# Two-layer transformer trunk with differential and dilated attention, gating and embeddings

A Trainium2 kernel in Tile, and a series of changes to it. Each change is traced through the code, then its result is given.

The kernel runs two layers over 512 tokens of width 1024, and each layer works through twelve weight chunks named in `SEQ`, with products taken as high and low `F32R` parts. `Plan` turns positions into a call order, and the proxies of `Machine` only log the operations that those calls make. `schedule` groups the PE operations of one call into a node, derives edges from overlapping tile regions and from a per-bank "sums" key, and emits an order in which a node follows all of its predecessors. `replay` then issues that order, and the framework adds the semaphores. Operands live in SBUF tiles such as `XY`, `RING`, `FR` and `ST`, and the eight PSUM banks are split into two for the units and six handed out in turn by `bank()`.

## The inputs

The reference program's inputs, by name, type and shape:

~~~text
x: float32 [1, 512, 1024]
p: float32 [2, 1, 512, 256]
attn_norm_gain: float32 [2, 1024]
w_in: float32 [2, 1024, 4096]
w_out: float32 [2, 1024, 1024]
lambda_q1: float32 [2, 64]
lambda_k1: float32 [2, 64]
lambda_q2: float32 [2, 64]
lambda_k2: float32 [2, 64]
subln_gain: float32 [2, 128]
ple_norm_gain: float32 [2, 1024]
w_ple_gate: float32 [2, 1024, 1024]
w_ple: float32 [2, 256, 1024]
final_norm_gain: float32 [1024]
~~~

## The kernel

This version passes the check below.

~~~python
import bisect
import math
import numpy as np
import concourse.bass as bass
from concourse import mybir
from concourse.masks import make_identity
F32 = mybir.dt.float32
F32R = mybir.dt.float32r
AF = mybir.ActivationFunctionType
OP = mybir.AluOpType
PSUM = bass.MemoryType.PSUM
DRAM = bass.MemoryType.DRAM
D = 1024
S = 512
DEPTH = 2
HD = 64
PLE = 256
T = S // 128
KB = D // 128
ROPE_THETA = 500000.0
ROPE_DIM = 16
NEG = -1.0e30
EPS = 1e-6
SUB_EPS = 1e-5
QOFF = [0, 128, 384, 768]
UNITS = 48
def const_tables():
    half = ROPE_DIM // 2
    inv = np.power(np.float32(ROPE_THETA),
                   -np.arange(half, dtype=np.float32) * np.float32(2.0 / ROPE_DIM)).astype(np.float32)
    ang = (np.arange(S, dtype=np.float32)[:, None] * inv[None, :]).astype(np.float32)
    cos, sin = np.cos(ang).T, np.sin(ang).T
    c = np.ones((128, S), np.float32)
    s = np.zeros((128, S), np.float32)
    for h in (0, 64):
        c[h:h + half] = cos
        c[h + half:h + ROPE_DIM] = cos
        s[h:h + half] = -sin
        s[h + half:h + ROPE_DIM] = sin
    r = np.arange(128)[:, None]
    k = np.arange(512)[None, :]
    dist = 384 + r - k
    mult = (((dist >= 0) & (dist <= 128)).astype(np.int64) + ((dist >= 0) & (dist % 4 == 0))
            + ((dist >= 0) & (dist % 16 == 0)))
    ma = np.where(mult > 0, 8.0 * np.log(np.maximum(mult, 1)), NEG).astype(np.float32)
    md = np.where(dist >= 0, 0.0, NEG).astype(np.float32)
    return np.ascontiguousarray(np.stack([c, s, ma, md], axis=1))
class Plan:
    def __init__(self):
        self.pieces, self.items = [], []
    def pe(self, t, us, f, *a):
        self.pieces.append((t, len(self.pieces), us, f, a))
    def at(self, t, us, f, *a):
        self.items.append((t, us, f, a))
    def run(self, machine):
        clock, places, times, todo = 0.0, [], [], []
        for t, n, us, f, a in sorted(self.pieces, key=lambda x: x[:2]):
            todo.append((clock, 0, n, f, a))
            places.append(t)
            clock += us
            times.append(clock)
        for n, (t, us, f, a) in enumerate(self.items):
            i = bisect.bisect_right(places, t)
            todo.append(((times[i - 1] if i else 6.0 * t) + us, 1, n, f, a))
        for _, _, _, f, a in sorted(todo, key=lambda x: x[:3]):
            machine.call += 1
            f(*a)
class Machine:
    def __init__(self, nc):
        self.log, self.call = [], 0
        self.eng = {"PE": nc.tensor, "ACT": nc.scalar, "DVE": nc.vector, "POOL": nc.gpsimd, "SP": nc.sync}
    def proxy(self, e):
        return Proxy(self, e)
    @staticmethod
    def region(ap):
        shape = ap.tensor.shape
        row = 1
        for n in shape[1:]:
            row *= n
        pat = list(ap.ap)
        p0, off = divmod(ap.offset, row)
        if pat[0][0] == row:
            np_ = pat[0][1]
            free = pat[1:]
        else:
            np_, free = 128, pat
            return (0, 4), ((1 << row) - 1)
        if not free or free[-1][0] not in (0, 1):
            free = free + [(1, 1)]
        runs = [off]
        for st, n in free[:-1]:
            if st:
                runs = [r + st * i for r in runs for i in range(n)]
        n = free[-1][1] if free[-1][0] else 1
        m = 0
        for r in runs:
            m |= ((1 << n) - 1) << r
        return (p0 // 32, (p0 + np_ + 31) // 32), m
    def add(self, e, op, args, kw):
        outs = [args[0]] + ([kw["accum_out"]] if kw.get("accum_out") is not None else [])
        ins = [a for a in list(args[1:]) + [v for k, v in kw.items() if k != "accum_out"]
               if hasattr(a, "ap") and hasattr(a, "offset")]
        self.log.append((e, op, args, kw, outs, ins, self.call))
    @staticmethod
    def cost(e, op, args, kw):
        o = args[0]
        n = 1
        for x in o.shape[1:]:
            n *= x
        aps = [a for a in args[1:] if hasattr(a, "ap")]
        acc = kw.get("accum_out") is not None
        if e == "PE":
            if op == "transpose":
                return 0.109, 0.32
            return (n + 32) / 2400.0, n / 2400.0 + 0.24
        if op == "dma_start":
            return 0.45, (0.45, 4 * n * o.shape[0])
        if e == "ACT":
            by_row = any(hasattr(kw.get(k), "ap") for k in ("scale", "bias"))
            t = 0.18 + 0.00084 * n + (0.19 if acc else 0.0) + (0.1 if by_row else 0.0)
        elif e == "DVE":
            two = sum(a.space != PSUM and a.free_size() == n for a in aps) >= 2
            if n <= 8:
                t = 0.45 if op == "scalar_tensor_tensor" else 0.2
            elif op == "scalar_tensor_tensor" and two:
                t = 0.35 + 0.0014 * n
            elif two:
                t = 0.25 + 0.0015 * n
            else:
                t = 0.15 + 0.00106 * n + (0.08 if acc else 0.0)
        else:
            t = 0.6 if n <= 1 else 1.0 if n <= 8 else 0.1 + 0.0026 * n
        return t, t + 0.08
    def accesses(self, x):
        e, op, args, kw, outs, ins, call = x
        todo = []
        for aps, w in ((ins, False), (outs, True)):
            for a in aps:
                if a.space == DRAM and not a.name.startswith("hsave"):
                    continue
                if a.space == DRAM:
                    n = 1
                    for k in a.shape:
                        n *= k
                    key, (q0, q1), m = "hsave", (0, 1), ((1 << n // 512) - 1) << (a.offset // 512)
                else:
                    (q0, q1), m = self.region(a)
                    key = a.name
                for q in range(q0, q1):
                    todo.append(((key, q), m, w))
        if e == "PE":
            todo.append(((outs[0].name, "sums"), 1, True))
        return todo
    def schedule(self):
        log = self.log
        nodes, at_call = [], {}
        for i, x in enumerate(log):
            k = x[6] if x[0] == "PE" else None
            if k is not None and k in at_call:
                nodes[at_call[k]].append(i)
            else:
                if k is not None:
                    at_call[k] = len(nodes)
                nodes.append([i])
        N = len(nodes)
        eng = [log[n[0]][0] for n in nodes]
        busy, done = [0.0] * N, [None] * N
        for i, n in enumerate(nodes):
            for j in n:
                b, d = self.cost(*log[j][:4])
                done[i] = d if isinstance(d, tuple) else busy[i] + d
                busy[i] += b
        preds, seen = [None] * N, {}
        for i, n in enumerate(nodes):
            dep = set()
            for j in n:
                todo = self.accesses(log[j])
                for k, m, w in todo:
                    for p, mp, wp in seen.get(k, ()):
                        if (w or wp) and mp & m:
                            dep.add(p)
                for k, m, w in todo:
                    lst = seen.setdefault(k, [])
                    if w:
                        lst[:] = [(p, mp & ~m, wp) for p, mp, wp in lst if mp & ~m]
                    lst.append((i, m, w))
            dep.discard(i)
            preds[i] = sorted(dep)
        succ = [[] for _ in range(N)]
        for i, ps in enumerate(preds):
            for p in ps:
                succ[p].append(i)
        clock, want = START, [None] * N
        for i in range(N):
            if eng[i] == "PE":
                want[i] = clock
                clock += busy[i]
        end = clock + 10.0
        def lag(i):
            c = done[i]
            return c[0] + 2.0 + c[1] / 200e3 if isinstance(c, tuple) else c
        for i in range(N - 1, -1, -1):
            w = want[i] if want[i] is not None else end
            for s in succ[i]:
                w = min(w, want[s] - lag(i) - (MARGIN if eng[s] == "PE" and eng[i] != "PE" else 0.0))
            want[i] = w
        left = [len(p) for p in preds]
        ready_at = [0.0] * N
        free = dict.fromkeys(self.eng, 0.0)
        dma, landed = 0.0, []
        waiting = {e: [] for e in self.eng}
        for i in range(N):
            if not left[i]:
                waiting[eng[i]].append(i)
        order = []
        for _ in range(N):
            best = None
            for e, lst in waiting.items():
                if not lst:
                    continue
                t = max(free[e], min(ready_at[i] for i in lst))
                if best is None or t < best[0]:
                    best = (t, e)
            t, e = best
            i = min((i for i in waiting[e] if ready_at[i] <= t + 1e-9), key=lambda i: (want[i], i))
            waiting[e].remove(i)
            order.append((t, len(order), i))
            free[e] = t + busy[i]
            if isinstance(done[i], tuple):
                t = max([t] + landed[-8:-7])
                free[e] = t + busy[i]
                dma = max(dma, t + 1.4) + done[i][1] / 230e3
                fin = dma + 0.6
                landed.append(fin)
            else:
                fin = t + done[i]
            for s in succ[i]:
                if eng[s] == "PE":
                    r = t + busy[i] if e == "PE" else fin + MARGIN
                else:
                    r = fin
                ready_at[s] = max(ready_at[s], r)
                left[s] -= 1
                if not left[s]:
                    waiting[eng[s]].append(s)
        self.model = (max(free.values()), order, nodes, eng, busy, preds)
        return [j for _, _, i in order for j in nodes[i]]
    def replay(self):
        for i in self.schedule():
            e, op, args, kw = self.log[i][:4]
            getattr(self.eng[e], op)(*args, **kw)
class Proxy:
    def __init__(self, machine, e):
        self.machine, self.e = machine, e
    def __getattr__(self, op):
        def call(*args, **kw):
            self.machine.add(self.e, op, args, kw)
        return call
START = 8.0
MARGIN = 1.5
SEQ = ["vd", "d0", "d1", "va", "a0", "a1", "gd", "ga", "o0", "o1", "p0", "p1"]
QD = [7.6, 8.6, 9.6, 10.6, 11.6, 12.6, 13.6, 14.6]
QA = [19.6, 20.6, 21.6, 22.6, 23.6, 24.6, 25.6, 26.6]
LT, LP, LO = 1.5, 2.15, 1.3
PASSES = ((0, 0), (0, 1), (1, 0))
TO = [0, 512, 896, 1152]
def trunk(tc, x, p, w_in, w_out, w_gate, w_ple, final_gain, tables, xt, gt, lams, sub, out):
    nc = tc.nc
    x2 = x.rearrange("b s d -> (b s) d")
    out2 = out.rearrange("b s d -> (b s) d")
    M = Machine(nc)
    ACT, DVE, POOL, SPQ, PE = (M.proxy(e) for e in ("ACT", "DVE", "POOL", "SP", "PE"))
    mm = PE.matmul
    with tc.tile_pool(name="sb", bufs=1) as sb, tc.tile_pool(name="ps", bufs=1, space=PSUM) as psp, \
            tc.tile_pool(name="dr", bufs=1, space=DRAM) as drp:
        XY = [sb.tile([128, 16 * 512], F32R, name=f"xy{i}") for i in range(2)]
        NPAIR = 5
        RING = sb.tile([128, NPAIR, 2, 2, 512], F32R, name="ring")
        NSTG = 3
        STG = sb.tile([128, NSTG, 2, 512], F32, name="stg")
        QK = sb.tile([128, 2, 6, 512], F32R, name="qk")
        NT = sb.tile([128, 3, 512], F32R, name="nt")
        FR = sb.tile([128, 12 * 512], F32, name="fr")
        PT = sb.tile([128, 2, 1280], F32R, name="pt")
        OF = sb.tile([128, 8, 512], F32, name="of")
        MISC = sb.tile([128, 3, 512], F32, name="misc")
        CT = sb.tile([128, 4, 512], F32, name="ct")
        CR = sb.tile([128, 3, 512], F32, name="cr")
        GT = sb.tile([128, DEPTH * 2 * KB], F32, name="gt")
        IDT = sb.tile([128, 128], F32, name="idt")
        ST = sb.tile([128, 192], F32, name="st")
        hsave = drp.tile([D, S], F32, name="hsave")
        BANK = [psp.tile([128, 512], F32, name=f"b{i}") for i in range(8)]
        C, SN, MA, MD = (CT[:, i, :] for i in range(4))
        NHALF = ST[:, 0:4]
        LAM = [ST[:, 4 + l:5 + l] for l in range(DEPTH)]
        GSUB = [ST[:, 8 + l:9 + l] for l in range(DEPTH)]
        SS = ST[:, 16:32]
        RS = ST[:, 32:36]
        RS0 = ST[:, 136:140]
        VAR = ST[:, 36:40]
        RF = ST[:, 140:144]
        DST = ST[:, 40:56]
        HST = ST[:, 64:128]
        C0, SN0, RB = (CR[:, i, :] for i in range(3))
        FRB = FR.rearrange("p (b n) -> p b n", n=512)
        def HC(kb):
            return FRB[:, kb, :]
        def H(t, h):
            return FRB[:, t + 8 * (1 - h), :]
        XN = H
        SQ = [FRB[:, 8 + i, :] for i in range(2)]
        ACC = FRB[:, 10, :]
        PB = [FR[:, 1280 * i:1280 * (i + 1)] for i in range(3)]
        RT = [[FR[:, 3840 + 1024 * i + 512 * j:3840 + 1024 * i + 512 * (j + 1)] for j in range(2)]
              for i in range(2)]
        def UT(reg, lo, kb):
            return XY[reg][:, (8 * lo + kb) * 512:(8 * lo + kb + 1) * 512]
        def VD(reg, j):
            return XY[reg][:, j * 1024:(j + 1) * 1024].rearrange("p (h s d) -> p h s d", h=4, s=2)
        def VA(reg, j):
            return XY[reg][:, 4096 + j * 1024:4096 + (j + 1) * 1024].rearrange(
                "p (h s d) -> p h s d", h=8, s=2)
        GN = [OF[:, 2 * i:2 * i + 2, :].rearrange("p a n -> p (a n)") for i in range(2)]
        PTF = OF[:, 4:6, :]
        TH = [OF[:, 6 + i, :] for i in range(2)]
        GP = [OF[:, 2 + i, :] for i in range(2)]
        PLT = [PT[:, i, 0:1024].rearrange("p (k n) -> p k n", k=2) for i in range(2)]
        plan = Plan()
        at, pe = plan.at, plan.pe
        nbank = [0]
        NWARM = 14
        def bank():
            nbank[0] += 1
            return BANK[2 + (nbank[0] - 1) % 6]
        def move(dst, src):
            SPQ.dma_start(dst.bitcast(F32), src.bitcast(F32))
        loads = []
        def add_pair(t, us, src, hi, lo, eng):
            loads.append((t, us, src, hi, lo, eng))
        def stage(n):
            return OF[:, 4:6, :] if n == NSTG else STG[:, (n - (n > NSTG)) % NSTG]
        def emit_loads():
            order = sorted(range(len(loads)), key=lambda i: loads[i][:2])
            for n, i in enumerate(order):
                t, us, src, hi, lo, eng = loads[i]
                st = stage(n)
                def load(st=st, src=src):
                    SPQ.dma_start(st, src)
                def high(st=st, hi=hi):
                    ACT.activation(hi, st, AF.Copy)
                def low(k, st=st, hi=hi, lo=lo, eng=eng):
                    eng[k].tensor_sub(lo[:, k], st[:, k], hi[:, k])
                if n <= NSTG:
                    at(-10, 54.05 + 0.1 * n, load)
                else:
                    prev = loads[order[n - NSTG - (n < 2 * NSTG + 1)]]
                    at(prev[0], prev[1] + 3.5, load)
                at(t, us, high)
                for k in range(2):
                    at(t, us + 1.0 + 0.5 * k, low, k)
        npair = [0]
        def chunk(s0, src, k0=0):
            slots = {}
            for r in range(4):
                slot = npair[0] % NPAIR
                npair[0] += 1
                row = (r + k0 // 2) % 4
                slots[row] = slot
                if s0 == 0:
                    t, us = -10, 62.0 + 0.05 * r
                    eng = [DVE, POOL]
                else:
                    t, us = (s0 - 1.5, 0.0) if r == 0 else (s0 - 1 + 0.25 * r, 0.1)
                    eng = [POOL, POOL] if r < 3 else [DVE, POOL]
                add_pair(t, us, src[row], RING[:, slot, 0], RING[:, slot, 1], eng)
            def w(lo, kb):
                return RING[:, slots[kb // 2], lo, kb % 2, :]
            return w
        nunit = [0]
        def unit(s, w, ureg, kind, idx, done, k0=0, cols=slice(0, 512), length=1.0):
            o = BANK[nunit[0] % 2][:, cols]
            nunit[0] += 1
            def part(i):
                kb = (i + k0) % KB
                for n, (ul, wl) in enumerate(PASSES):
                    if kind == "tok":
                        a, b = UT(ureg, ul, kb)[:, idx * 128:(idx + 1) * 128], w(wl, kb)[:, cols]
                    else:
                        a, b = w(wl, kb)[:, idx * 128:(idx + 1) * 128], UT(ureg, ul, kb)
                    mm(o, a, b, start=(i == 0 and n == 0), stop=(i == KB - 1 and n == 2))
            for i in range(KB):
                pe(s + length * i / 8, 0.648 * length, part, i)
            done(s + 0.99 * length, o)
        def units_by_rows(s0, w, ureg, dones):
            o = [BANK[0], BANK[1], bank(), bank()]
            def part(r, t):
                for kb in (2 * r, 2 * r + 1):
                    for n, (ul, wl) in enumerate(PASSES):
                        mm(o[t], UT(ureg, ul, kb)[:, t * 128:(t + 1) * 128], w(wl, kb),
                           start=(kb == 0 and n == 0), stop=(kb == KB - 1 and n == 2))
            for r in range(4):
                for t in range(T):
                    pe(s0 + r + 0.25 * t, 1.362, part, r, t)
            for t in range(T):
                dones[t](s0 + 3.2 + 0.25 * t, o[t])
        def split(kb, reg, g):
            gain = GT[:, g * KB + kb:g * KB + kb + 1]
            ACT.activation(UT(reg, 0, kb), HC(kb), AF.Copy, scale=gain)
            DVE.scalar_tensor_tensor(UT(reg, 1, kb), HC(kb), gain, UT(reg, 0, kb), op0=OP.mult, op1=OP.subtract)
        def squares(kb):
            to = SQ[kb % 2] if kb else ACC
            ACT.activation(to, HC(kb), AF.Square)
            if kb:
                POOL.tensor_add(ACC, ACC, to)
        def factors(tt, scale):
            b = {}
            def tr():
                b[0] = bank()
                for t in range(T):
                    PE.transpose(b[0][:, t * 128:(t + 1) * 128], ACC[:, t * 128:(t + 1) * 128], IDT)
            def f():
                DVE.tensor_reduce(VAR, b[0].rearrange("p (t n) -> p t n", n=128), axis=mybir.AxisListType.X, op=OP.add)
                DVE.tensor_scalar(VAR, VAR, scale / D, scale * EPS, op0=OP.mult, op1=OP.add)
                POOL.tensor_tensor(RS, VAR, NHALF, op=OP.pow)
            pe(tt, 0.436, tr)
            at(tt, 0.1, f)
        def spread(tt, rs, rot):
            b = {}
            def tr():
                b[0] = bank()
                for t in range(T):
                    PE.transpose(b[0][:, t * 128:(t + 1) * 128], rs[:, t:t + 1].to_broadcast([128, 128]), IDT)
            def f():
                ACT.activation(RB, b[0], AF.Copy)
                if rot:
                    DVE.tensor_mul(C0, C, b[0])
                    DVE.tensor_mul(SN0, SN, b[0])
            pe(tt, 0.436, tr)
            at(tt, 0.1, f)
        def sumsq(t, h):
            ACT.activation(GP[h], H(t, h), AF.Square, scale=1.0 / 32, accum_out=SS[:, 2 * t + h:2 * t + h + 1])
        def rstd(t, to=RS):
            DVE.tensor_scalar(VAR[:, t:t + 1], SS[:, 2 * t:2 * t + 1], SS[:, 2 * t + 1:2 * t + 2],
                              EPS, op0=OP.add, op1=OP.add)
            POOL.tensor_tensor(to[:, t:t + 1], VAR[:, t:t + 1], NHALF[:, 0:1], op=OP.pow)
        def xn(t, h, gain):
            DVE.scalar_tensor_tensor(XN(t, h), H(t, h), RF[:, t:t + 1],
                                     gain[:, 512 * h:512 * (h + 1)], op0=OP.mult, op1=OP.mult)
        def load_gain(i, src):
            SPQ.dma_start(GN[i], src.partition_broadcast(128))
        def setup():
            DVE.memset(PT[:, 0, 0:512].bitcast(F32), 0.0)
            DVE.memset(NHALF, -0.5)
            for i in range(2):
                for e in range(2):
                    POOL.memset(QK[64 - 64 * e:128 - 64 * e, i, 4 + e].bitcast(F32), 0.0)
            ACT.activation(ST[:, 132:136], NHALF, AF.Exp)
            make_identity(nc, IDT)
        def load_gt():
            SPQ.dma_start(GT, gt)
        def load_xt(r):
            SPQ.dma_start(FRB[:, 2 * r:2 * r + 2, :], xt[:, 2 * r:2 * r + 2, :])
        def xt_hi(kb):
            ACT.activation(UT(0, 0, kb), FRB[:, kb, :], AF.Copy, scale=GT[:, kb:kb + 1])
        def xt_lo(kb):
            DVE.scalar_tensor_tensor(UT(0, 1, kb), FRB[:, kb, :], GT[:, kb:kb + 1], UT(0, 0, kb),
                                     op0=OP.mult, op1=OP.subtract)
        X0 = [FR[:, 4096:5120], FR[:, 5120:6144], GN[0], GN[1]]
        def load_x(t):
            SPQ.dma_start(X0[t], x2[t * 128:(t + 1) * 128, :])
        def x_sumsq(t, h):
            v = X0[t][:, 512 * h:512 * h + 512]
            acc = SS[:, 2 * t + h:2 * t + h + 1]
            if h:
                ACT.activation(v, v, AF.Square, scale=1.0 / 32, accum_out=acc)
            else:
                DVE.tensor_tensor_reduce(v, v, v, scale=1.0 / D, scalar=0.0, op0=OP.mult, op1=OP.add,
                                         accum_out=acc)
        def warm_up():
            b = bank()
            for i in range(NWARM):
                mm(b, PT[:, 0, 0:128], PT[:, 0, 0:512], start=(i == 0), stop=(i == NWARM - 1))
        def load_tables(i):
            SPQ.dma_start(CT[:, 2 * i:2 * i + 2, :], tables[:, 2 * i:2 * i + 2, :])
        LR = MISC[:, 0, :].rearrange("p (l a d) -> p l a d", l=DEPTH, a=4)
        def load_lambdas():
            SPQ.dma_start(MISC[:, 0, :], lams.partition_broadcast(128))
            SPQ.dma_start(ST[:, 8:8 + DEPTH], sub)
        def lambdas():
            tmp = ST[:, 128:132]
            prod = MISC[:, 2, 0:256].rearrange("p (l c d) -> p l c d", l=DEPTH, c=2)
            DVE.tensor_mul(prod, LR[:, :, 0::2, :], LR[:, :, 1::2, :])
            DVE.tensor_reduce(tmp, MISC[:, 2, 0:256].rearrange("p (c d) -> p c d", d=HD),
                              axis=mybir.AxisListType.X, op=OP.add)
            ACT.activation(tmp, tmp, AF.Exp)
            for l in range(DEPTH):
                li = 0.8 - 0.6 * math.exp(-0.3 * l)
                DVE.scalar_tensor_tensor(LAM[l], tmp[:, 2 * l + 1:2 * l + 2], -li,
                                         tmp[:, 2 * l:2 * l + 1], op0=OP.add, op1=OP.subtract)
                DVE.tensor_scalar(GSUB[l], GSUB[l], 0.5 * (1.0 - li), None, op0=OP.mult)
        def st(us, f, *a):
            at(-10, 60 + us, f, *a)
        st(-9, setup)
        st(-8.5, load_gt)
        for r in range(4):
            st(-6 + 0.1 * r, load_xt, r)
        at(0, 0.5, load_tables, 0)
        at(0, 0.6, load_tables, 1)
        at(0, 0.7, load_lambdas)
        at(3.5, 0, lambdas)
        pe(-3, 6.0, warm_up)
        for kb in range(KB):
            st(2.0 + 0.1 * kb, xt_hi, kb)
            st(2.05 + 0.1 * kb, xt_lo, kb)
        for t in range(T):
            st(3.0 + 0.3 * t, load_x, t)
            for h in range(2):
                st(3.1 + 0.3 * t, x_sumsq, t, h)
            st(3.2 + 0.3 * t, rstd, t, RS0)
        spread(2.5, RS0, True)
        nP = [0]
        nst = [0]
        def softmax_rows(b, pr, e, mask):
            r = {}
            buf = QK[:, pr % 2]
            q, k1, k2 = buf[:, e], buf[:, 2 + e], buf[:, 4 + e]
            def qk(i):
                if i == 0:
                    r["P"] = PB[nP[0] % 3]
                    nP[0] += 1
                    s = HST[:, 16 * (nst[0] % 4):16 * (nst[0] % 4) + 16]
                    nst[0] += 1
                    r["m"], r["d"], r["r"] = (s[:, 4 * j:4 * j + 4] for j in range(3))
                if i in (0, 2, 3):
                    r["b"] = bank()
                o = r["b"][:, 128:384] if i == 1 else r["b"][:, 0:(i + 1) * 128]
                r[i] = o
                n = (i + 1) * 128
                mm(o, q[:, i * 128:(i + 1) * 128], k1[:, 0:n], start=True, stop=False)
                mm(o, q[:, i * 128:(i + 1) * 128], k2[:, 0:n], start=False, stop=True)
            def pq(i):
                return r["P"][:, QOFF[i]:QOFF[i] + (i + 1) * 128]
            def mx(i):
                DVE.tensor_tensor_reduce(pq(i), r[i], mask[:, 512 - (i + 1) * 128:], scale=-0.125,
                                         scalar=3.0e38, op0=OP.add, op1=OP.min,
                                         accum_out=r["m"][:, i:i + 1])
            def ex(i):
                ACT.activation(pq(i), pq(i), AF.Exp, bias=r["m"][:, i:i + 1], scale=-1.0,
                               accum_out=r["d"][:, i:i + 1])
            def rec():
                DVE.reciprocal(r["r"], r["d"])
            r["rec"] = rec
            for i in range(4):
                pe(b + (0.0, 0.01, 0.13, 0.26)[i], (0.11, 0.22, 0.33, 0.43)[i], qk, i)
                at(b + (0.01, 0.01, 0.13, 0.26)[i], 0.1 + 0.05 * i, mx, i)
                at(b + 0.26, (0.3, 0.7, 1.2, 1.8)[i], ex, i)
            r["pq"] = pq
            return r
        def transposed(tb, r):
            bk = {}
            W, O = [512, 384, 384], [0, 512, 896]
            def tr(g):
                bk[g] = bank()
                c = 0
                for j in ((0,), (1,), (2, 3))[g]:
                    for i in range(j, 4):
                        PE.transpose(bk[g][:, c:c + 128], r["pq"](i)[:, j * 128:(j + 1) * 128], IDT)
                        c += 128
            def hi(g):
                ACT.activation(PT[:, 0, O[g]:O[g] + W[g]], bk[g][:, :W[g]], AF.Copy)
            def lo(g):
                DVE.tensor_sub(PT[:, 1, O[g]:O[g] + W[g]], bk[g][:, :W[g]], PT[:, 0, O[g]:O[g] + W[g]])
            for g in range(3):
                pe(tb + 0.13 * g, (0.436, 0.327, 0.327)[g], tr, g)
                at(tb + 0.13 * g, 0.1, hi, g)
                at(tb + 0.13 * g, 0.65, lo, g)
        def head_a(l, B, pr, e, vreg):
            b = B + QA[2 * pr + e]
            r = softmax_rows(b, pr, e, MA)
            def norm(i):
                ACT.activation(r["pq"](i), r["pq"](i), AF.Copy, scale=r["r"][:, i:i + 1])
            at(b + 0.26, 2.6, r["rec"])
            for i in range(4):
                at(b + 0.26, 2.7 + 0.5 * i, norm, i)
            transposed(b + LT, r)
            o = {}
            def pv(j):
                if j == 0:
                    o[0] = bank()
                v = VA(vreg, j)[:, 2 * pr + e].rearrange("p s d -> p (s d)")
                for lo in range(2):
                    mm(o[0][:, j * 128:], v, PT[:, lo, TO[j]:TO[j] + 512 - j * 128],
                       start=(j == 0 and lo == 0), stop=(j == 3 and lo == 1))
            def ev1():
                ACT.activation(MISC[0:64, e, :], o[0][64:128, :], AF.Copy, scale=0.5)
            def ev2():
                DVE.scalar_tensor_tensor(OF[64 * e:64 * e + 64, pr, :], o[0][0:64, :], 0.5, MISC[0:64, e, :],
                                         op0=OP.mult, op1=OP.add)
            for j in range(4):
                pe(b + LP + 0.05 * j, (0.432, 0.324, 0.216, 0.216)[j], pv, j)
            at(b + LP + 0.15, 0.1, ev1)
            at(b + LP + 0.15, 0.65, ev2)
        def head_d(l, B, pr, vreg):
            r1 = softmax_rows(B + QD[2 * pr], pr, 0, MD)
            b = B + QD[2 * pr + 1]
            r2 = softmax_rows(b, pr, 1, MD)
            def lam():
                r2["rec"]()
                DVE.scalar_tensor_tensor(r2["r"], r1["d"], LAM[l], r2["r"], op0=OP.mult, op1=OP.mult)
                DVE.scalar_tensor_tensor(r1["r"], r1["d"], SUB_EPS, r1["d"], op0=OP.mult, op1=OP.mult)
            def comb(i):
                DVE.scalar_tensor_tensor(r1["pq"](i), r2["pq"](i), r2["r"][:, i:i + 1], r1["pq"](i),
                                         op0=OP.mult, op1=OP.add)
            at(b + 0.26, 2.6, lam)
            for i in range(4):
                at(b + 0.26, 2.8 + 0.5 * i, comb, i)
            transposed(b + LT, r1)
            o = {}
            def pv(i):
                if i % 2 == 0:
                    o[i // 2] = bank()
                ob = o[i // 2][:, (i % 2) * 256:(i % 2) * 256 + 256]
                for j in range(i + 1):
                    v = VD(vreg, j)[:, pr].rearrange("p s d -> p (s d)")
                    for lo in range(2):
                        c = TO[j] + (i - j) * 128
                        mm(ob, PT[:, lo, c:c + 128], v, start=(j == 0 and lo == 0),
                           stop=(j == i and lo == 1))
            tmp = MISC[:, 0, :].rearrange("p (i d) -> p i d", i=4)
            ot = MISC[:, 1, :].rearrange("p (i d) -> p i d", i=4)
            jk = MISC[:, 2, 0:128]
            def half(g, s):
                return o[g].rearrange("p (i s d) -> p i s d", i=2, s=2)[:, :, s, :]
            def ev1(g):
                ACT.activation(tmp[:, 2 * g:2 * g + 2, :], half(g, 1), AF.Copy)
            def ev2(g):
                DVE.tensor_add(ot[:, 2 * g:2 * g + 2, :], half(g, 0), tmp[:, 2 * g:2 * g + 2, :])
            def sq(i):
                ACT.activation(jk, ot[:, i, :], AF.Square, accum_out=DST[:, i:i + 1])
            def rs():
                DVE.scalar_tensor_tensor(DST[:, 4:8], DST[:, 0:4], 1.0 / 128, r1["r"], op0=OP.mult, op1=OP.add)
                POOL.tensor_tensor(DST[:, 8:12], DST[:, 4:8], NHALF, op=OP.pow)
            def sc():
                DVE.tensor_mul(ot, ot, DST[:, 8:12].unsqueeze(2).to_broadcast([128, 4, 128]))
            def tr():
                o[2] = bank()
                for i in range(4):
                    PE.transpose(o[2][:, i * 128:(i + 1) * 128], ot[:, i, :], IDT)
            def ev3():
                ACT.activation(OF[:, 4 + pr, :], o[2], AF.Copy, scale=GSUB[l])
            for i in range(4):
                pe(b + LP + 0.07 * i, 0.218 * (i + 1), pv, i)
            for g in range(2):
                at(b + LP + 0.07 + 0.14 * g, 0.1, ev1, g)
                at(b + LP + 0.07 + 0.14 * g, 0.45, ev2, g)
            e = b + LP + 0.21
            for i in range(4):
                at(e, 0.8 + 0.3 * i, sq, i)
            at(e, 2.1, rs)
            at(e, 3.4, sc)
            pe(e + LO, 0.436, tr)
            at(e + LO, 0.1, ev3)
        SHUF = list(range(8, 16)) + list(range(8)) + list(range(16, 32))
        nrt = [0]
        def qk_done(pr, isk):
            def done(t, o):
                r = {}
                buf = QK[:, pr % 2]
                def rot1():
                    r[0] = RT[nrt[0] % 2]
                    nrt[0] += 1
                    DVE.stream_shuffle(r[0][1], o, SHUF)
                    DVE.tensor_mul(r[0][0], o, C0)
                def rot2():
                    POOL.tensor_mul(r[0][1], r[0][1], SN0)
                    POOL.tensor_add(r[0][0], r[0][0], r[0][1])
                def hi():
                    ACT.activation(NT[:, 2 * isk], r[0][0], AF.Copy)
                def lo():
                    if not isk:
                        DVE.tensor_sub(NT[:, 1], r[0][0], NT[:, 0])
                        return
                    for e in range(2):
                        a = slice(64 * e, 64 * e + 64)
                        DVE.tensor_sub(buf[a, 4 + e], r[0][0][a], NT[a, 2])
                def place_hi():
                    for e in range(2):
                        src = NT[64 * e:64 * e + 64, 2 * isk]
                        move(buf[64 * e:64 * e + 64, 2 * isk + e], src)
                        if isk:
                            move(buf[64 - 64 * e:128 - 64 * e, 2 + e], src)
                def place_lo():
                    for e in range(2):
                        move(buf[64 - 64 * e:128 - 64 * e, e], NT[64 * e:64 * e + 64, 1])
                at(t, 0.05, rot1)
                at(t, 1.3, rot2)
                at(t, 3.9, hi)
                at(t, 4.4, place_hi)
                at(t, 4.4, lo)
                if not isk:
                    at(t, 5.0, place_lo)
            return done
        def v_done(view, nh, rs):
            def done(t, o):
                src = o.rearrange("p (h d) -> p h d", h=nh)
                def hi():
                    ACT.activation(view[:, :, 0, :], src, AF.Copy, scale=rs)
                def lo():
                    DVE.scalar_tensor_tensor(view[:, :, 1, :], src, rs, view[:, :, 0, :],
                                             op0=OP.mult, op1=OP.subtract)
                at(t, 0.05, hi)
                at(t, 0.6, lo)
            return done
        def gate_done(kb, ureg, lo_from):
            def done(t, o):
                sg = MISC[:, 2, :]
                def f():
                    g = RT[1][kb % 2]
                    DVE.tensor_mul(g, o, RB)
                    ACT.activation(sg, g, AF.Tanh, scale=0.5)
                    DVE.scalar_tensor_tensor(sg, sg, 1.0, g, op0=OP.add, op1=OP.mult)
                def g():
                    DVE.tensor_mul(OF[:, kb, :], OF[:, kb, :], sg)
                def hi():
                    ACT.activation(UT(ureg, 0, kb), OF[:, kb, :], AF.Copy)
                def lo():
                    DVE.tensor_sub(UT(ureg, 1, kb), OF[:, kb, :], UT(ureg, 0, kb))
                at(t, 0.05, f)
                at(t, 1.3, g)
                at(t, 2.0, hi)
                at(max(t, lo_from + 0.1 * (kb % 4)), 2.5, lo)
            return done
        def wout_done(kb, reg, g):
            def done(s, o):
                def add():
                    DVE.tensor_add(HC(kb), HC(kb), o)
                at(s, 0.05, add)
                at(s, 0.7, split, kb, reg, g)
                at(s, 1.3, squares, kb)
            return done
        def ple_c_done(kb, r, reg, g):
            def done(s, o):
                th, gp = TH[kb % 2], GP[kb % 2]
                def f():
                    DVE.tensor_mul(gp, o, RB)
                    ACT.activation(th, gp, AF.Tanh, scale=0.5)
                    DVE.scalar_tensor_tensor(th, th, 1.0, r[0], op0=OP.add, op1=OP.mult)
                def add():
                    DVE.tensor_add(HC(kb), HC(kb), th)
                def save():
                    SPQ.dma_start(hsave[kb * 128:(kb + 1) * 128, :], HC(kb))
                at(s, 0.05, f)
                at(s, 1.3, add)
                at(s, 2.0, split, kb, reg, g)
                at(s, 2.6, squares, kb)
                at(s, 2.7, save)
            return done
        def ple_done(t, h, r, ht, cols=slice(0, 512)):
            def done(s, o):
                th = TH[t % 2][:, cols]
                hh = H(t, h)[:, cols]
                def f():
                    ACT.activation(th, o, AF.Tanh, scale=RS[:, t:t + 1])
                    DVE.scalar_tensor_tensor(th, th, 1.0, r[0][:, cols], op0=OP.add, op1=OP.mult)
                def g():
                    DVE.tensor_add(hh, ht[0][:, cols], th)
                at(s, 0.05, f)
                at(s, 1.3, g)
                if cols == slice(0, 512):
                    at(s, 1.9, sumsq, t, h)
            return done
        def last_norm(s):
            a, b = slice(0, 256), slice(256, 512)
            acc = [SS[:, 8 + i:9 + i] for i in range(3)]
            t = T - 1
            def first():
                DVE.tensor_scalar(acc[0], SS[:, 2 * t:2 * t + 1], EPS, None, op0=OP.add)
            def half_sumsq(i):
                c = (a, b)[i]
                DVE.tensor_tensor_reduce(TH[t % 2][:, c], H(t, 1)[:, c], H(t, 1)[:, c], scale=1.0 / D,
                                         scalar=acc[i], op0=OP.mult, op1=OP.add, accum_out=acc[i + 1])
            def gained():
                POOL.tensor_mul(XN(t, 0), H(t, 0), GN[0][:, 0:512])
                POOL.tensor_mul(XN(t, 1)[:, a], H(t, 1)[:, a], GN[0][:, 512:768])
            def scale():
                POOL.tensor_tensor(RF[:, t:t + 1], acc[2], NHALF[:, 0:1], op=OP.pow)
            def finish():
                rows = slice(t * 128, (t + 1) * 128)
                DVE.tensor_scalar(XN(t, 1)[:, a], XN(t, 1)[:, a], RF[:, t:t + 1], None, op0=OP.mult)
                SPQ.dma_start(out2[rows, 512:768], XN(t, 1)[:, a])
                ACT.activation(XN(t, 0), XN(t, 0), AF.Copy, scale=RF[:, t:t + 1])
                ACT.dma_start(out2[rows, 0:512], XN(t, 0))
                DVE.scalar_tensor_tensor(XN(t, 1)[:, b], H(t, 1)[:, b], RF[:, t:t + 1], GN[0][:, 768:1024],
                                         op0=OP.mult, op1=OP.mult)
                SPQ.dma_start(out2[rows, 768:1024], XN(t, 1)[:, b])
            at(s, 0.1, first)
            at(s + 0.495, 1.8, half_sumsq, 0)
            at(s + 0.495, 1.9, gained)
            at(s + 0.99, 1.8, half_sumsq, 1)
            at(s + 0.99, 1.9, scale)
            at(s + 0.99, 2.0, finish)
        for l in range(DEPTH):
            B = UNITS * l
            X, Y = l % 2, 1 - l % 2
            wi = w_in[l]
            at_of = {name: B + 4 * i for i, name in enumerate(SEQ)}
            def qk_chunk(name, g):
                s0 = at_of[name]
                w = chunk(s0, wi[CHUNK[name]])
                for n, c in enumerate((0, 2, 1, 3)):
                    unit(s0 + n, w, X, "col", c, qk_done(2 * g + n // 2, n % 2))
            def v_chunk(name, view, nh):
                s0 = at_of[name]
                w = chunk(s0, wi[CHUNK[name]])
                dones = [v_done(view(Y, t), nh, (RS if l else RS0)[:, t:t + 1]) for t in range(T)]
                if name == SEQ[0]:
                    units_by_rows(s0, w, X, dones)
                    return
                for t in range(T):
                    unit(s0 + t, w, X, "tok", t, dones[t])
            def g_chunk(name, kb0):
                s0 = at_of[name]
                w = chunk(s0, wi[CHUNK[name]])
                for i in range(4):
                    unit(s0 + i, w, X, "col", i, gate_done(kb0 + i, Y, B + QA[7] + LP + 0.2))
            def o_chunk(name, h):
                s0 = at_of[name]
                w = chunk(s0, w_out[l, h], 4)
                for c in range(4):
                    unit(s0 + c, w, Y, "col", c, wout_done(4 * h + c, X, 2 * l + 1), 4)
                if h:
                    factors(s0 + 4.45, 4.0 if l else 1.0)
                    if l == 0:
                        spread(s0 + 4.8, RS, False)
            def p_chunk(name, h):
                s0 = at_of[name]
                w = chunk(s0, w_gate[l, h])
                for t in range(T):
                    r, ht = {}, {}
                    def ple_mm(t=t, r=r, l=l):
                        r[0] = bank()
                        n = 0
                        tt = slice(t * 128, (t + 1) * 128)
                        for kb in range(2):
                            for ul, wl in PASSES:
                                if l == 0:
                                    a, b = QK[:, h, 2 * wl + kb, tt], PLT[ul][:, kb, :]
                                else:
                                    a, b = PLT[ul][:, kb, tt], QK[:, h, 2 * wl + kb, :]
                                mm(r[0], a, b, start=(n == 0), stop=(n == 5))
                                n += 1
                    def h_tr(t=t, ht=ht):
                        ht[0] = bank()
                        for k in range(4):
                            PE.transpose(ht[0][:, k * 128:(k + 1) * 128],
                                         HC(4 * h + k)[:, t * 128:(t + 1) * 128], IDT)
                    pe(s0 + t + (0.7 if t + 1 < T else 0.2), 1.296, ple_mm)
                    e = s0 + t + 0.99
                    if l + 1 < DEPTH:
                        unit(s0 + t, w, X, "col", t, ple_c_done(4 * h + t, r, Y, 2 * l + 2))
                        continue
                    pe(s0 + t + (0.6 if t + 1 < T else 0.1), 0.436, h_tr)
                    if h and t + 1 == T:
                        for i in range(2):
                            c = slice(256 * i, 256 * i + 256)
                            unit(s0 + t + 0.5 * i, w, X, "tok", t, ple_done(t, h, r, ht, c), 0, c, 0.5)
                        last_norm(s0 + t)
                        continue
                    unit(s0 + t, w, X, "tok", t, ple_done(t, h, r, ht))
                    if h:
                        def fin(t=t):
                            rstd(t, RF)
                            for k in range(2):
                                xn(t, k, GN[0])
                                SPQ.dma_start(out2[t * 128:(t + 1) * 128, 512 * k:512 * k + 512], XN(t, k))
                        at(e, 2.6, fin)
                if h and l + 1 < DEPTH:
                    factors(s0 + 5.4, 1.0)
                    spread(s0 + 6.3, RS, True)
            for name in SEQ:
                if name == "vd":
                    v_chunk(name, VD, 4)
                elif name == "va":
                    v_chunk(name, VA, 8)
                elif name[0] == "d":
                    qk_chunk(name, int(name[1]))
                elif name[0] == "a":
                    qk_chunk(name, int(name[1]))
                elif name == "gd":
                    g_chunk(name, 4)
                elif name == "ga":
                    g_chunk(name, 0)
                elif name[0] == "o":
                    o_chunk(name, int(name[1]))
                else:
                    p_chunk(name, int(name[1]))
            for pr in range(4):
                head_d(l, B, pr, Y)
                for e in range(2):
                    head_a(l, B, pr, e, Y)
            def reload(t, l=l):
                SPQ.dma_start(FRB[:, 2 * t:2 * t + 2, :], xt[:, 2 * t:2 * t + 2, :] if l == 0 else
                              hsave[256 * t:256 * t + 256].rearrange("(b p) n -> p b n", p=128))
            for t in range(T):
                at(B + 29.6 + 0.1 * t, 0, reload, t)
            def load_p(l=l):
                SPQ.dma_start(PTF, p[l])
            def p_hi(kb):
                ACT.activation(PLT[0][:, kb, :], PTF[:, kb, :], AF.Copy, scale=0.5)
            def p_lo(kb):
                DVE.scalar_tensor_tensor(PLT[1][:, kb, :], PTF[:, kb, :], 0.5, PLT[0][:, kb, :],
                                         op0=OP.mult, op1=OP.subtract)
            at(B + 33.0, 0, load_p)
            for kb in range(2):
                at(B + 35.3 + 0.3 * kb, 0.1, p_hi, kb)
                at(B + 35.3 + 0.3 * kb, 0.65, p_lo, kb)
            if l + 1 == DEPTH:
                at(B + 33.2, 0, load_gain, 0, final_gain)
            for h in range(2):
                add_pair(B + 36.4 + 2 * h, 0, w_ple[l, h, 0], QK[:, h, 0:2], QK[:, h, 2:4], [POOL, POOL])
        emit_loads()
        with tc.manual_schedule():
            plan.run(M)
            M.replay()
_INS = ["x", "p", "w_in", "w_out", "w_ple_gate", "w_ple", "final_norm_gain"]
def layout(name, a):
    a = np.asarray(a)
    if name == "p":
        a = a[:, 0].transpose(0, 2, 1).reshape(DEPTH, 2, 128, S).transpose(0, 2, 1, 3)
    elif name in ("w_in", "w_out", "w_ple_gate", "w_ple"):
        if name == "w_in":
            qa, ka, va, ga, qd, kd, vd, gd = np.split(a, 8, axis=2)
            cols = [c[:, :, 256 * g:256 * g + 256] for q, k in ((qa, ka), (qd, kd)) for g in range(2) for c in (q, k)]
            a = np.concatenate(cols + [va, ga, vd, gd], axis=2)
        d, k, n = a.shape
        a = a.reshape(d, k // 256, 2, 128, n // 512, 512).transpose(0, 4, 1, 3, 2, 5)
    return np.ascontiguousarray(a)
CHUNK = {"a0": 0, "a1": 1, "d0": 2, "d1": 3, "va": 4, "ga": 5, "vd": 6, "gd": 7}
def kernel(**inputs):
    import concourse.bacc as _bacc
    import concourse.tile as _tile
    from concourse.bass_utils import run_bass_kernel_spmd as _run
    nc = _bacc.Bacc("TRN2", target_bir_lowering=False, num_devices=1, dynamic_dma_scratch_size=1024)
    arrays, args = {}, []
    for name in _INS + ["tables", "xt", "gt", "lams", "sub"]:
        if name == "xt":
            a = np.ascontiguousarray(np.asarray(inputs["x"])[0].T.reshape(KB, 128, S).transpose(1, 0, 2))
        elif name == "gt":
            a = np.stack([np.asarray(inputs[v]) for v in ("attn_norm_gain", "ple_norm_gain")], axis=1)
            a = np.ascontiguousarray(a.reshape(DEPTH * 2 * KB, 128).T)
        elif name == "lams":
            a = np.ascontiguousarray(np.stack([np.asarray(inputs[f"lambda_{v}"]) for v in ("q1", "k1", "q2", "k2")],
                                              axis=1).reshape(DEPTH * 4 * HD))
        elif name == "sub":
            a = np.ascontiguousarray(np.asarray(inputs["subln_gain"]).T)
        else:
            a = const_tables() if name == "tables" else layout(name, inputs[name])
        arrays[f"in_{name}_dram"] = a
        args.append(nc.dram_tensor(f"in_{name}_dram", a.shape, mybir.dt.from_np(a.dtype),
                                   kind="ExternalInput").ap())
    args.append(nc.dram_tensor("out_0_dram", (1, S, D), F32, kind="ExternalOutput").ap())
    with _tile.TileContext(nc) as tc:
        trunk(tc, *args)
    r = _run(nc, [arrays], core_ids=[0])
    return r.results[0]["out_0_dram"]
~~~

## The check

Each version is built for the chip and then run in the instruction-level simulator with its race detector on. The run must end, and the outputs must be finite and agree with the reference within bounds. A version can fail by a data race (a PSUM bank conflict among them), a semaphore race, a deadlock, NaN or inf, wrong values, a read of memory that it has not written, or a refusal by the build. The simulator fills memory that was never written with NaN and refuses most reads of bytes that still belong to an earlier tile. Tile gives a tile its slot at its first write; tiles of one tag take their slots in the order in which the code first writes them, while other ready work may be reordered; a deadlock over slots is found when the kernel is built.

## Change 1, to the kernel above

~~~diff
--- before.py
+++ after.py
@@ -113,8 +113,6 @@
             if op == "transpose":
                 return 0.109, 0.32
             return (n + 32) / 2400.0, n / 2400.0 + 0.24
-        if op == "dma_start":
-            return 0.45, (0.45, 4 * n * o.shape[0])
         if e == "ACT":
             by_row = any(hasattr(kw.get(k), "ap") for k in ("scale", "bias"))
             t = 0.18 + 0.00084 * n + (0.19 if acc else 0.0) + (0.1 if by_row else 0.0)
@@ -128,8 +126,11 @@
                 t = 0.25 + 0.0015 * n
             else:
                 t = 0.15 + 0.00106 * n + (0.08 if acc else 0.0)
+        elif e == "POOL":
+            t = 0.6 if n <= 1 else 1.0 if n <= 8 else 0.1 + 0.0026 * n
         else:
-            t = 0.6 if n <= 1 else 1.0 if n <= 8 else 0.1 + 0.0026 * n
+            b = 4 * n * o.shape[0]
+            return 0.45, (0.45, b)
         return t, t + 0.08
     def accesses(self, x):
         e, op, args, kw, outs, ins, call = x
@@ -226,7 +227,7 @@
             waiting[e].remove(i)
             order.append((t, len(order), i))
             free[e] = t + busy[i]
-            if isinstance(done[i], tuple):
+            if e == "SP":
                 t = max([t] + landed[-8:-7])
                 free[e] = t + busy[i]
                 dma = max(dma, t + 1.4) + done[i][1] / 230e3
@@ -783,20 +784,22 @@
             def gained():
                 POOL.tensor_mul(XN(t, 0), H(t, 0), GN[0][:, 0:512])
                 POOL.tensor_mul(XN(t, 1)[:, a], H(t, 1)[:, a], GN[0][:, 512:768])
+            def partial():
+                DVE.tensor_scalar(VAR[:, t:t + 1], SS[:, 2 * t:2 * t + 1], acc[0], EPS, op0=OP.add, op1=OP.add)
             def scale():
-                POOL.tensor_tensor(RF[:, t:t + 1], acc[2], NHALF[:, 0:1], op=OP.pow)
+                POOL.tensor_tensor(VAR[:, t:t + 1], VAR[:, t:t + 1], acc[1], op=OP.add)
+                POOL.tensor_tensor(RF[:, t:t + 1], VAR[:, t:t + 1], NHALF[:, 0:1], op=OP.pow)
             def finish():
                 rows = slice(t * 128, (t + 1) * 128)
-                DVE.tensor_scalar(XN(t, 1)[:, a], XN(t, 1)[:, a], RF[:, t:t + 1], None, op0=OP.mult)
-                SPQ.dma_start(out2[rows, 512:768], XN(t, 1)[:, a])
                 ACT.activation(XN(t, 0), XN(t, 0), AF.Copy, scale=RF[:, t:t + 1])
-                ACT.dma_start(out2[rows, 0:512], XN(t, 0))
+                SPQ.dma_start(out2[rows, 0:512], XN(t, 0))
                 DVE.scalar_tensor_tensor(XN(t, 1)[:, b], H(t, 1)[:, b], RF[:, t:t + 1], GN[0][:, 768:1024],
                                          op0=OP.mult, op1=OP.mult)
-                SPQ.dma_start(out2[rows, 768:1024], XN(t, 1)[:, b])
-            at(s, 0.1, first)
+                DVE.tensor_scalar(XN(t, 1)[:, a], XN(t, 1)[:, a], RF[:, t:t + 1], None, op0=OP.mult)
+                SPQ.dma_start(out2[rows, 512:1024], XN(t, 1))
             at(s + 0.495, 1.8, half_sumsq, 0)
             at(s + 0.495, 1.9, gained)
+            at(s + 0.495, 1.95, partial)
             at(s + 0.99, 1.8, half_sumsq, 1)
             at(s + 0.99, 1.9, scale)
             at(s + 0.99, 2.0, finish)
~~~

The change moves the DMA cost into the SP branch of `cost`, keys the DMA model on `e == "SP"`, and reworks `last_norm`: `first` is no longer scheduled, `partial` is added, and `finish` issues two SP stores. Two things are to be checked: whether every `acc` column that `half_sumsq`, `partial` and `scale` read is written beforehand, and whether every `dma_start` is issued through `SPQ`.

`acc` still names `SS[:, 8:9]` to `SS[:, 10:11]`, which are columns 24 to 26 of `ST`. The only write of `acc[0]` is inside `first`, and `at(s, 0.1, first)` is deleted. `sumsq` and `x_sumsq` fill `SS` columns 0 to 7, and the other views of `ST` end at column 9 or start at column 32. `half_sumsq(0)` takes `scalar=acc[0]` and `partial` takes `acc[0]` as an operand, so both DVE instructions read column 24 of `ST` with nothing written there. `schedule` finds no writer of that column, so no edge places them after one, and whichever is replayed first meets the unwritten bytes.

A second fault lies behind it: `half_sumsq(1)` writes `acc[2]`, while `scale` adds `acc[1]`, so the last 256 columns never reach `VAR`. That sum is consumed only after the reads of `acc[0]`.

`finish` now stores through `SPQ` twice, and every other `dma_start` already goes through `SPQ`. The final `else` therefore gives each DMA its tuple, and this place holds. The unwritten column of `ST` decides.

Verdict: it reads memory that it has not written, or goes out of bounds.

Result: the version read memory that it had not written, or went out of bounds.

~~~text
RuntimeError: Attempt to read data for sbuf tensor st_77 (id: 20) accessed memory that's uninitialized
~~~

## Change 2, to the kernel above

~~~diff
--- before.py
+++ after.py
@@ -113,8 +113,6 @@
             if op == "transpose":
                 return 0.109, 0.32
             return (n + 32) / 2400.0, n / 2400.0 + 0.24
-        if op == "dma_start":
-            return 0.45, (0.45, 4 * n * o.shape[0])
         if e == "ACT":
             by_row = any(hasattr(kw.get(k), "ap") for k in ("scale", "bias"))
             t = 0.18 + 0.00084 * n + (0.19 if acc else 0.0) + (0.1 if by_row else 0.0)
~~~

The change deletes the `dma_start` case from `cost`, so DMAs are costed by the ACT branch or the final `else` branch. Two things are to be checked: whether `schedule` and its `lag` handle a DMA node whose `done` is a plain number, and whether the new order still places each DMA after every overlapping access logged before it.

`SPQ.dma_start` now reaches the final `else`: a load of 1024 elements per partition costs 0.1 + 0.0026 × 1024, about 2.76, and returns two plain numbers. The one `ACT.dma_start` takes the ACT branch with n = 512 and no `scale` or `bias`, about 0.61. `schedule` stores `busy[i] + d`, `lag` returns it as it is, and `isinstance(done[i], tuple)` is false, so `fin = t + done[i]` is always set. No line unpacks a number.

`preds` is built from `accesses` alone, over tile names, quadrants and element masks, with `hsave` as its own key and a "sums" key that keeps the PE nodes of one bank in logged order; `cost` has no part in it. A node joins `waiting` only once it has no predecessor left, so each DMA still follows every earlier logged access that overlaps it where either of the two writes. The times only choose among ready nodes. The `landed` limit was a figure of the model, while the framework's semaphores make consumers wait. The Trainium skill, in "DMA: Bandwidth & Descriptors", names the full semaphore increment as the sign that data has landed. A worse estimate changes the order, not a result.

Verdict: it passes the check.

Result: the version passed the check.

## Change 3, to the kernel above

This one passes the check and is taken as given; a later change starts from it.

~~~diff
--- before.py
+++ after.py
@@ -413,7 +413,7 @@
             ACT.activation(to, HC(kb), AF.Square)
             if kb:
                 POOL.tensor_add(ACC, ACC, to)
-        def factors(tt, scale):
+        def factors(tt, scale, to=RS):
             b = {}
             def tr():
                 b[0] = bank()
~~~

## Change 4, on top of change 3

~~~diff
--- before.py
+++ after.py
@@ -264,9 +264,8 @@
 LT, LP, LO = 1.5, 2.15, 1.3
 PASSES = ((0, 0), (0, 1), (1, 0))
 TO = [0, 512, 896, 1152]
-def trunk(tc, x, p, w_in, w_out, w_gate, w_ple, final_gain, tables, xt, gt, lams, sub, out):
+def trunk(tc, p, w_in, w_out, w_gate, w_ple, final_gain, tables, xt, gt, lams, sub, out):
     nc = tc.nc
-    x2 = x.rearrange("b s d -> (b s) d")
     out2 = out.rearrange("b s d -> (b s) d")
     M = Machine(nc)
     ACT, DVE, POOL, SPQ, PE = (M.proxy(e) for e in ("ACT", "DVE", "POOL", "SP", "PE"))
@@ -422,7 +421,7 @@
             def f():
                 DVE.tensor_reduce(VAR, b[0].rearrange("p (t n) -> p t n", n=128), axis=mybir.AxisListType.X, op=OP.add)
                 DVE.tensor_scalar(VAR, VAR, scale / D, scale * EPS, op0=OP.mult, op1=OP.add)
-                POOL.tensor_tensor(RS, VAR, NHALF, op=OP.pow)
+                POOL.tensor_tensor(to, VAR, NHALF, op=OP.pow)
             pe(tt, 0.436, tr)
             at(tt, 0.1, f)
         def spread(tt, rs, rot):
@@ -466,19 +465,8 @@
         def xt_lo(kb):
             DVE.scalar_tensor_tensor(UT(0, 1, kb), FRB[:, kb, :], GT[:, kb:kb + 1], UT(0, 0, kb),
                                      op0=OP.mult, op1=OP.subtract)
-        X0 = [FR[:, 4096:5120], FR[:, 5120:6144], GN[0], GN[1]]
-        def load_x(t):
-            SPQ.dma_start(X0[t], x2[t * 128:(t + 1) * 128, :])
-        def x_sumsq(t, h):
-            v = X0[t][:, 512 * h:512 * h + 512]
-            acc = SS[:, 2 * t + h:2 * t + h + 1]
-            if h:
-                ACT.activation(v, v, AF.Square, scale=1.0 / 32, accum_out=acc)
-            else:
-                DVE.tensor_tensor_reduce(v, v, v, scale=1.0 / D, scalar=0.0, op0=OP.mult, op1=OP.add,
-                                         accum_out=acc)
         def warm_up():
-            b = bank()
+            b = BANK[7]
             for i in range(NWARM):
                 mm(b, PT[:, 0, 0:128], PT[:, 0, 0:512], start=(i == 0), stop=(i == NWARM - 1))
         def load_tables(i):
@@ -513,12 +501,10 @@
         for kb in range(KB):
             st(2.0 + 0.1 * kb, xt_hi, kb)
             st(2.05 + 0.1 * kb, xt_lo, kb)
-        for t in range(T):
-            st(3.0 + 0.3 * t, load_x, t)
-            for h in range(2):
-                st(3.1 + 0.3 * t, x_sumsq, t, h)
-            st(3.2 + 0.3 * t, rstd, t, RS0)
-        spread(2.5, RS0, True)
+        for kb in range(KB):
+            st(4.0 + 0.5 * kb, squares, kb)
+        factors(2.8, 1.0, RS0)
+        spread(3.05, RS0, True)
         nP = [0]
         nst = [0]
         def softmax_rows(b, pr, e, mask):
@@ -923,7 +909,7 @@
         with tc.manual_schedule():
             plan.run(M)
             M.replay()
-_INS = ["x", "p", "w_in", "w_out", "w_ple_gate", "w_ple", "final_norm_gain"]
+_INS = ["p", "w_in", "w_out", "w_ple_gate", "w_ple", "final_norm_gain"]
 def layout(name, a):
     a = np.asarray(a)
     if name == "p":
~~~

The change removes input `x`, computes `RS0` from `xt` with `squares` and `factors`, moves the first `spread` to 3.05, and fixes the warm-up on `BANK[7]`. Two things are to be checked: whether `factors` writes `RS0` in the log before `spread` and `v_done` read it, and whether the arguments `kernel` passes still match the parameters of `trunk`.

`squares(kb)` is logged at 4.0 to 7.5 and sums the eight `xt` blocks into `ACC`. The warm-up takes 6.0 on the PE clock and twelve pieces of 1.362 follow, so the transposes of `factors` at 2.8 are called at 22.344 and end at 22.78. Its `f`, which now writes `to`, here `RS0`, comes at 22.88. The piece at 3.0 runs from 22.78 to 24.142, and `spread` at 3.05 is called at 24.142. `v_done` hangs on 3.2 or later. `RS0` is thus written before either reads it, and other callers keep `RS`.

`args` holds the six names of `_INS`, then `tables`, `xt`, `gt`, `lams`, `sub` and the output: twelve, in the order of `trunk` after `tc`. `xt` is still built from `inputs["x"]`.

Two layers of `units_by_rows` draw four banks while the plan is built. `factors` then draws `BANK[6]` and `spread` `BANK[7]`, clear of the open groups in `BANK[0]` to `BANK[3]`. The fixed warm-up bank offsets the extra draw, so later draws keep their banks.

Verdict: it passes the check.

Result: the version passed the check.

## Change 5, on top of change 4

~~~diff
--- before.py
+++ after.py
@@ -504,7 +504,7 @@
         for kb in range(KB):
             st(4.0 + 0.5 * kb, squares, kb)
         factors(2.8, 1.0, RS0)
-        spread(3.05, RS0, True)
+        spread(3.0, RS0, True)
         nP = [0]
         nst = [0]
         def softmax_rows(b, pr, e, mask):
~~~

The change moves the first `spread` of `RS0` from plan position 3.05 to 3.0. Two things are to be checked: whether `plan.run` calls the `f` of `factors` that writes `RS0` before the `tr` of `spread` that reads it, and whether the piece at 3.0 from `units_by_rows` keeps its accumulation in its own bank beside that transpose.

The pieces are sorted by position and then by registration number. `spread` is registered before the layer loop, so at 3.0 its `tr` stands ahead of `part(3, 0)` from `units_by_rows`. The warm-up and twelve pieces bring the clock to 22.344, and the transposes of `factors` end at 22.78. `tr` of `spread` is therefore called at 22.78, while `f` of `factors`, set by `at(tt, 0.1, f)`, is called at 22.88.

The log thus holds the read of `RS0` before its only write. `schedule` finds no earlier writer, and the later `pow` instead gains an edge that makes it wait for the transpose. `RS0` is `ST[:, 136:140]`, still filled with NaN. The plan has drawn four banks while it was built, `factors` draws `BANK[6]` and `spread` draws `BANK[7]`, so its four 128 by 128 transposes put NaN in all 65536 elements of `b7`.

`part(3, 0)` accumulates into `BANK[0]`, so the transpose in `BANK[7]` disturbs no group.

Verdict: it produces NaN or inf.

Result: the version produced NaN or inf.

~~~text
NonfiniteError: b7_86 has 65536 nan elements, 100%
~~~
